# A change to a kernel

A Trainium2 kernel in raw Bass. Each change is traced through the code before it is run; then its result is given, and at the end why.

## The inputs

From the reference program:

~~~python
D_MODEL = 1024
BATCH = 1
SEQ = 1024
DEPTH = 2
GRID_W = 64
CTX_LEN = 256
HEAD_DIM = 64
ROPE_THETA = 10000.0
NORM_EPS = 1e-6
Q_BLOCK = 128
MIX_WIDTH = D_MODEL
A_HEADS = (MIX_WIDTH // 2) // (2 * HEAD_DIM)
A_QK = A_HEADS * 2 * HEAD_DIM
A_VDIM = 2 * HEAD_DIM
A_WIDTH = A_HEADS * A_VDIM
B_HEADS = (MIX_WIDTH // 2) // HEAD_DIM
B_WIDTH = B_HEADS * HEAD_DIM
NA_ROWS = 8
NA_COLS = 16
EVEN_IN = 2 * A_QK + A_WIDTH + 3 * B_WIDTH
C_HEADS = (MIX_WIDTH // 2) // HEAD_DIM
C_KV_HEADS = 2
C_REP = C_HEADS // C_KV_HEADS
C_Q = C_HEADS * HEAD_DIM
C_KV = C_KV_HEADS * HEAD_DIM
WINDOW = 128
D_HEADDIM = 64
D_INNER = MIX_WIDTH // 2
D_HEADS = D_INNER // D_HEADDIM
D_GROUPS = 2
D_HPG = D_HEADS // D_GROUPS
D_STATE = 128
D_CONV = 5
D_XBC = D_INNER + 2 * D_GROUPS * D_STATE
SSD_CHUNK = 128
ODD_IN = C_Q + 2 * C_KV + D_XBC + D_INNER + 2 * D_HEADS
N_EXPERTS = 16
EXPERT_FF = D_MODEL
CAPACITY_FACTOR = 2
~~~

The reference program's inputs, by name, type and shape:

~~~text
x: float32 [1, 1024, 1024]
c: float32 [1, 1024]
ctx: float32 [1, 256, 1024]
c_ctx: float32 [1024]
l0_w_mod: float32 [1024, 6144]
l0_b_mod: float32 [6144]
l0_g_pre_mix: float32 [1024]
l0_g_post_mix: float32 [1024]
l0_g_pre_ffn: float32 [1024]
l0_g_post_ffn: float32 [1024]
l0_w_in: float32 [1024, 3072]
l0_w_out: float32 [1024, 1024]
l0_lam_q1: float32 [64]
l0_lam_k1: float32 [64]
l0_lam_q2: float32 [64]
l0_lam_k2: float32 [64]
l0_subln_g: float32 [128]
l0_rpb: float32 [8, 15, 31]
l0_w_router: float32 [1024, 16]
l0_w_gate: float32 [16, 1024, 1024]
l0_w_up: float32 [16, 1024, 1024]
l0_w_down: float32 [16, 1024, 1024]
l1_w_mod: float32 [1024, 6144]
l1_b_mod: float32 [6144]
l1_g_pre_mix: float32 [1024]
l1_g_post_mix: float32 [1024]
l1_g_pre_ffn: float32 [1024]
l1_g_post_ffn: float32 [1024]
l1_w_in: float32 [1024, 2320]
l1_w_out: float32 [1024, 1024]
l1_sinks: float32 [8]
l1_conv_w: float32 [5, 1, 1024]
l1_conv_b: float32 [1024]
l1_a_log_f: float32 [8]
l1_a_log_b: float32 [8]
l1_dt_bias_f: float32 [8]
l1_dt_bias_b: float32 [8]
l1_d_skip: float32 [8]
l1_gnorm_g: float32 [512]
l1_w_router: float32 [1024, 16]
l1_w_gate: float32 [16, 1024, 1024]
l1_w_up: float32 [16, 1024, 1024]
l1_w_down: float32 [16, 1024, 1024]
~~~

## The kernel

This version passes the check below. Parts that the changes do not touch are left out, as marked.

~~~python
from contextlib import ExitStack
import math
import concourse.bass as bass
from concourse import mybir
F32 = mybir.dt.float32
I32 = mybir.dt.int32
U32 = mybir.dt.uint32
ALU = mybir.AluOpType
ACT = mybir.ActivationFunctionType
AX = mybir.AxisListType
P = 128
BANK = 512
D = 1024
KD = D // P
SEQ, CTX = 1024, 256
NTX, NTC = SEQ // P, CTX // P
# ... lines 17 to 20 left out
E = 16
CAPX, CAPC = 2 * SEQ // E, 2 * CTX // E
HD = 64
START = 1
# ... lines 25 to 53 left out
    def sb(self, name, shape, dt=F32):
        return self.stack.enter_context(self.nc.sbuf_tensor(f"{self.name}_{name}", shape, dt))
    def ps(self, name, shape, dt=F32):
        return self.stack.enter_context(self.nc.psum_tensor(f"{self.name}_{name}_ps", shape, dt))
# ... lines 58 to 74 left out
    def sb(self, name, shape, dt=F32):
        return self.stack.enter_context(self.nc.sbuf_tensor(f"{self.name}_{name}", shape, dt, side=self.side))
# ... lines 77 to 83 left out
        self.eng, self.sem, self.before, self.base, self.n = eng, sem, 0, 0, 0
# ... lines 85 to 89 left out
        self.before, self.n, self.per = self.before + self.n, 0, per
# ... lines 91 to 95 left out
def after(eng, sem, value):
    if not isinstance(value, int) or value > 0:
        eng.wait_ge(sem, START + value)
# ... lines 99 to 111 left out
    HALF = NT // 2
    ORDER = [half * (NT // 2) + p for p in range(NT // 2) for half in range(2)]
# ... lines 114 to 125 left out
    def load(self, sp):
        for i in range(2):
            sp.dma_start(self.xt[:, i], self.rows(self.ORDER[i])).then_inc(self.xt_in[i], 16)
        sp.dma_start(self.g[:], columns(self.g_pre)).then_inc(self.g_in, 16)
        sp.dma_start(self.w[:, 0], self.w_rows[:, :, 0:BANK]).then_inc(self.w_sem[0], 16)
        for i in range(2, self.SLOTS):
            sp.dma_start(self.xt[:, i], self.rows(self.ORDER[i])).then_inc(self.xt_in[i], 16)
# ... lines 133 to 135 left out
        cond = st.sb("cond", [P, 2, KD])
        gate = K.gate
        w = st.sb("w", [P, KD, THIRD])
        bias = st.sb("bias", [P, BANK])
        rows = st.sb("rows", [P, BANK])
        acc = st.ps("acc", [P, BANK])
        cond_in, bias_in, exp_done, silu_done, acc_done, rows_done, stored, step = (
            st.sem(n) for n in ("cond_in", "bias_in", "exp_done", "silu_done", "acc_done", "rows_done", "stored", "step"))
        w_in = [st.sem(f"w_in{k}") for k in range(KD)]
# ... lines 145 to 185 left out
        self.nc, self.rest, self.acc, self.gate = nc, rest, acc, K.gate
# ... lines 187 to 189 left out
        self.rows = st.sb("mod_rows", [P, len(rest), BANK])
        self.bias_in, self.multiplied, self.added, self.stored = (st.sem("mod_" + n) for n in ("bias_in", "multiplied", "added", "stored"))
        self.w_in = [st.sem(f"mod_w_in{s}") for s in range(self.SLOTS)]
    def load(self, eng, n):
        a, k = divmod(n, KD)
        if n >= self.SLOTS:
            eng.wait_ge(self.multiplied, START + n - self.SLOTS + 1)
        eng.dma_start(self.w[:, n % self.SLOTS, :], self.rest[a][0][k * P:(k + 1) * P, :]).then_inc(self.w_in[n % self.SLOTS], 16)
# ... lines 198 to 201 left out
    def multiply(self, pe, n):
        a, k = divmod(n, KD)
        pe.wait_ge(self.w_in[n % self.SLOTS], START + 16 * (n // self.SLOTS + 1))
        if k == 0 and a >= 1:
            pe.wait_ge(self.added, START + GROUPS * a)
        for j in range(GROUPS):
            mm = self.nc.tensor.matmul(self.acc[strip(j), :], self.gate[:, :, k], self.w[:, n % self.SLOTS, j * BANK:(j + 1) * BANK],
                                       start=(k == 0), stop=(k == KD - 1))
        mm.then_inc(self.multiplied, 1)
# ... lines 211 to 227 left out
        sb, sem = self.sb, self.sem
# ... lines 229 to 236 left out
        self.rows = proj.rearrange("(t p) n -> p t n", p=P)
# ... lines 238 to 257 left out
        which, tiles = self.PREP[at]
# ... lines 259 to 266 left out
        which, tiles = self.PREP[at]
        act.wait_ge(self.t_done, START + at + 1)
        to = (self.qT, self.kT)[which][0][:, tiles[0] * P:(tiles[-1] + 1) * P]
        self.nc.scalar.activation(to, T[at % 2][:, 0:len(tiles), :].rearrange("p a b -> p (a b)"), ACT.Copy,
                                  scale=SCALE if which == 0 else 1.0).then_inc(self.t_out, 1)
def project(nc, K, begun, following, res, mod, w_in, proj, window_bias):
    ROUNDS = w_in.shape[1] // BANK
    SLOTS, ORDER, PAIRS = ProjectAhead.SLOTS, ProjectAhead.ORDER, ProjectAhead.HALF
    HALF, COLS = KD // 2, BANK // 2
    BLOCKS = ROUNDS * PAIRS
    STEPS = 7
    TURNED = (BLOCKS - 6, 6)
    xt, w, g, xt_in, w_sem = begun.xt, begun.w, begun.g, begun.xt_in, begun.w_sem
    with Stage(nc, "proj0") as st:
        xn = st.sb("xn", [P, 2, D])
        sq = st.sb("sq", [P, D])
        ms = st.sb("ms", [P, NT])
# ... lines 284 to 286 left out
        rows = st.sb("rows", [P, 3, HALF, PAIRS * P])
        cols = st.sb("cols", [P, 2, 3, HALF, COLS])
        kept = st.sb("kept", [P, 3, COLS])
        ob = st.sb("ob", [P, 2, 2, BANK])
        tp = [[st.ps(f"tp{s}{h}", [P, 4, P]) for h in range(2)] for s in range(2)]
        X = [st.ps(f"x{s}", [P, BANK]) for s in range(2)]
        Z, W = st.ps("z", [P, BANK]), st.ps("w", [P, BANK])
        T = tp[0]
# ... lines 295 to 304 left out
        left, right = slice(0, COLS), slice(COLS, BANK)
        upper, lower = slice(0, HALF), slice(HALF, KD)
        def tokens(p, half):
            t = half * PAIRS + p
            return slice(t * P, (t + 1) * P)
# ... lines 310 to 365 left out
                def keep(b):
                    act.wait_ge(mm_done, START + b * STEPS + 1)
                    after(act, dve_out, 3 * b)
                    nc.scalar.activation(kept[:, 0], X[b % 2][:, left], ACT.Copy).then_inc(act_out, 1)
                    act.wait_ge(mm_done, START + b * STEPS + 2)
                    nc.scalar.activation(kept[:, 1], Z[:, left], ACT.Copy).then_inc(act_out, 1)
                    act.wait_ge(mm_done, START + b * STEPS + 3)
                    nc.scalar.activation(kept[:, 2], X[b % 2][:, left], ACT.Copy).then_inc(act_out, 1)
                def last_quarter(b):
                    i, p = divmod(b, PAIRS)
                    act.wait_ge(mm_done, START + b * STEPS + STEPS)
                    if b >= 2:
                        act.wait_ge(stored[b % 2], START + 32 * (b // 2))
                    nc.scalar.activation(ob[:, b % 2, 1, left], X[b % 2][:, left], ACT.Copy).then_inc(act_out, 1)
                    act.wait_ge(dve_out, START + 3 * b + 3)
                    act.dma_start(proj[tokens(p, 0), i * BANK:(i + 1) * BANK], ob[:, b % 2, 0]).then_inc(stored[b % 2], 16)
                    act.wait_ge(act_out, START + 4 * b + 4)
                    act.dma_start(proj[tokens(p, 1), i * BANK:(i + 1) * BANK], ob[:, b % 2, 1]).then_inc(stored[b % 2], 16)
# ... lines 384 to 466 left out
                def column_sums(i):
                    s = i % 2
                    b11, b12, b21, b22 = (w[:, s, k, c] for k in (upper, lower) for c in (left, right))
                    dve.wait_ge(w_sem[s], START + 16 * (i // 2 + 1))
                    after(dve, mm_done, (i - 1) * PAIRS * STEPS)
                    link(nc.vector.tensor_tensor(cols[:, s, 0], b12, b11, ALU.subtract))
                    nc.vector.tensor_tensor(b12, b22, b12, ALU.subtract)
                    link(nc.vector.tensor_tensor(cols[:, s, 1], b22, cols[:, s, 0], ALU.subtract))
                    link(nc.vector.tensor_tensor(cols[:, s, 2], b21, cols[:, s, 1], ALU.subtract))
                    dve.sem_inc(cols_done, 1)
# ... lines 477 to 535 left out
        self.gate = stack.enter_context(nc.sbuf_tensor("cond_gate", [P, 2, KD], F32))
# ... lines 537 to 551 left out
    to = dst[:].rearrange("p t (n two) -> p t n two", two=2)
# ... lines 553 to 558 left out
def differential_attention(nc, K, first, following, proj, layer_idx, out, rest):
# ... lines 560 to 571 left out
        first, n = (0, NT) if t < NTX else (NTX, NTC)
        return [list(range(j, min(j + 4, first + n))) for j in range(first, first + n, 4)]
    PREP = first.PREP
# ... lines 575 to 581 left out
    with Stage(nc, "attn_a") as st:
# ... lines 583 to 592 left out
        sq = st.sb("sq", [P, 2, P])
        ms = st.sb("ms", [P, 2, NT])
# ... lines 595 to 598 left out
        sums = st.sb("sums", [P, SLOTS, 2])
# ... lines 600 to 602 left out
        T = [st.ps(f"t{s}", [P, 4, P]) for s in range(2)]
        O = st.ps("o", [P, BANK])
        const_in, rope_done, t_done, t_out, q_in, k_in = first.const_in, first.rope_done, first.t_done, first.t_out, first.q_in, first.k_in
        (s_done, r_done, c_done, a_done, o_done, o_out, lam_sum, lam_exp, dve_step, pool_step) = (st.sem(n) for n in (
            "s_done r_done c_done a_done o_done o_out lam_sum lam_exp dve_step pool_step").split())
# ... lines 608 to 613 left out
        rows = first.rows
        with nc.Block() as block:
# ... lines 616 to 670 left out
            def _(act):
# ... lines 672 to 679 left out
                def exp(n, m):
                    s, w = n % SLOTS, keys(n % NT)[1]
                    act.wait_ge(copied[m], START + chunk_at[n + 1])
                    if n >= SLOTS:
                        act.wait_ge(c_done, START + n - SLOTS + 1)
                    nc.scalar.activation(e[:, s, m, 0:w], e[:, s, m, 0:w], ACT.Exp, bias=nmx[:, s, m:m + 1], scale=-1.0,
                                         accum_out=sums[:, s, m:m + 1]).then_inc(exp_done[m], 1)
# ... lines 687 to 690 left out
                def output(n):
# ... lines 692 to 697 left out
                    nc.scalar.activation(sq[:, n % 2], O[:, 0:P], ACT.Square, scale=r[:, n % 4, 0:1],
                                         accum_out=ms[:, h % 2, t:t + 1]).then_inc(o_out, 1)
# ... lines 700 to 866 left out
class WindowBias:
# ... lines 868 to 871 left out
        self.zeroed, self.cleared, self.spread_done, self.masked, self.step = (
            st.sem(n) for n in ("zeroed", "cleared", "spread_done", "masked", "bias_step"))
# ... lines 874 to 876 left out
    def spread(self, sp):
# ... lines 878 to 888 left out
        def load(h):
            if h >= 2:
                sp.wait_ge(self.win_out[h % 2], START + 16 * (h // 2))
            sp.dma_start(self.win[:, h % 2].rearrange("w (b c) -> w b c", c=GRID), skew[:, h * 15:(h + 1) * 15, 15:15 + GRID]).then_inc(self.win_in[h % 2], 16)
# ... lines 893 to 902 left out
        link = Link(pool, self.step)
        link(nc.gpsimd.memset(mask[:], 0.0))
        link(nc.gpsimd.affine_select(out=mask[:, 0:48], in_=mask[:, 0:48], compare_op=ALU.is_ge, fill=NEG,
                                     base=8, pattern=[[1, 48]], channel_multiplier=-1))
        link(nc.gpsimd.affine_select(out=mask[:, 16:64], in_=mask[:, 16:64], compare_op=ALU.is_ge, fill=NEG,
                                     base=7 - 16, pattern=[[-1, 48]], channel_multiplier=1))
# ... lines 909 to 919 left out
        self.rows = proj.rearrange("(t p) n -> p t n", p=P)
# ... lines 921 to 927 left out
        self.turned = self.sb("turned", [P, KD // 2, queries])
        self.from_turned = range(4, 8) if n == 0 else range(0, 4)
        self.from_rows = range(0, 4) if n == 0 else range(4, 8)
        self.now = [k for k in range(KD) if n == 1 or k != 3]
        self.w = {k: self.sb(f"w{k}", [P, D]) for k in self.now}
        self.w_in = self.sem("w_in")
# ... lines 934 to 943 left out
def local_attention(nc, K, kind, proj, lines=None, sinks=None, first=None, following=None):
    near = kind == "near"
    PAIRS = 4
    NL = 5 if near else 3
    W = NL * P + CTX
# ... lines 949 to 965 left out
    def chunks(t):
        first, end = span(t)
# ... lines 968 to 980 left out
    PREP = Q_PREP + K_PREP if near else Q_PREP
# ... lines 982 to 995 left out
    with Stage(nc, "attn_" + kind) as st:
# ... lines 997 to 1009 left out
        sums = st.sb("sums", [P, SLOTS, 2])
# ... lines 1011 to 1013 left out
        T = [st.ps(f"tr{s}", [P, 4, P]) for s in range(3)]
        O = st.ps("o", [P, 2, 2, P])
        (ready, s_done, r_done, rw_done, t_done, o_done, o_out, pool_step, dve_step, const_in) = (st.sem(n) for n in (
            "ready s_done r_done rw_done t_done o_done o_out pool_step dve_step const_in").split())
# ... lines 1018 to 1022 left out
        rows = proj.rearrange("(t p) n -> p t n", p=P)
# ... lines 1024 to 1049 left out
        with nc.Block() as block:
# ... lines 1051 to 1137 left out
            def turned(eng, n, j):
# ... lines 1139 to 1142 left out
            def _(act):
                def exp(n, m):
                    s, (first, end) = n % SLOTS, span(tile(n))
                    act.wait_ge(copied[m], START + chunk_at[n + 1])
                    if n >= SLOTS:
                        act.wait_ge(r_done, START + n - SLOTS + 1)
                    if not near:
                        act.wait_ge(sunk, START + n + 1)
                        end = W + 1
                    nc.scalar.activation(e[:, s, m, first:end], e[:, s, m, first:end], ACT.Exp, bias=nmx[:, s, m:m + 1], scale=-1.0,
                                         accum_out=sums[:, s, m:m + 1]).then_inc(exp_done[m], 1)
# ... lines 1154 to 1254 left out
            def _(pe):
# ... lines 1256 to 1269 left out
                def score(n, j):
                    i, t = n // NQ, tile(n)
                    at, (c, w) = chunk_at[n] + j, chunks(t)[j]
                    if n % NQ == 0 and j == 0:
                        for s in range(2):
                            after(pe, t_out[s], turned_by(s, prepared(i)))
# ... lines 1276 to 1302 left out
                def turn_factor(n):
                    pe.wait_ge(rw_done, START + n + 1)
                    if n >= 1:
                        pe.wait_ge(o_out, START + n)
                    nc.tensor.transpose(O[:, n % 2, 1, :], rw[:, n % 4].rearrange("p m c -> p (m c)"), K.ident[:])
                for at, (which, tiles) in enumerate(FIRST):
                    prepare(0, which, tiles, at)
                for n in range(AHEAD):
                    for j in range(len(chunks(tile(n)))):
                        score(n, j)
                for n in range(ITEMS):
                    ahead = n + AHEAD
                    todo = list(range(len(chunks(tile(ahead))))) if ahead < ITEMS else []
# ... lines 1316 to 1322 left out
                    turn_factor(n)
                    for which, tiles in prep_of(n):
                        prepare(n // NQ + 1, which, tiles, turn_at[n + 1] - 1)
                    for j in range(turns):
                        weigh_values(n, j)
# ... lines 1328 to 1333 stand in the diff
        for k in w_late:
# ... lines 1335 to 1341 stand in the diff
        hT = st.sb("hT", [P, KD, P])
        sq = st.sb("sq", [P, D])
        gpost = st.sb("gpost", [P, D])
        gate = st.sb("gate", [P, 2, D])
        g = st.sb("g", [P, KD])
        shift = st.sb("shift", [P, 2, KD])
        gain = st.sb("gain", [P, 2, KD])
        ms = st.sb("ms", [P, 2, 2])
        rs = st.sb("rs", [P, 2, 2])
        nmx = st.sb("nmx", [P, 1])
        ex = st.sb("ex", [P, E])
        es = st.sb("es", [P, 1])
# ... lines 1354 to 1380 stand in the diff
                    sp.dma_start(xr[:, slot, :], res[at, :]).then_inc(x_in[slot], 16)
                load(0)
                load(1)
                for k in w_late:
                    first.load_chunk(sp, k, w[k], late_in)
                for c in range(conds):
                    sp.dma_start(gate[:, c, :], row(mod[c, 2 * D:3 * D], D)).then_inc(vec_in, 16)
                    sp.dma_start(shift[:, c, :], columns(mod[c, 3 * D:4 * D])).then_inc(vec_in, 16)
                    sp.dma_start(gain[:, c, :], columns(mod[c, 4 * D:5 * D])).then_inc(vec_in, 16)
                sp.dma_start(gpost[:], row(g_post, D)).then_inc(vec_in, 16)
                sp.dma_start(g[:], columns(g_pre)).then_inc(vec_in, 16)
# ... lines 1392 to 1400 stand in the diff
                link = Link(pool, pool_step)
                def rsqrt(n, which, done):
                    at = ms[:, n % 2, which:which + 1]
                    link(nc.gpsimd.tensor_tensor(at, at, K.eps[:, 0:1], ALU.add))
                    nc.gpsimd.tensor_tensor(rs[:, n % 2, which:which + 1], at, K.neg_half[:, 0:1], ALU.pow).then_inc(done, 1)
                for n in range(tiles):
                    pool.wait_ge(ms1, START + n + 1)
                    rsqrt(n, 0, rs1)
                    pool.wait_ge(ms2, START + n + 1)
# ... lines 1410 to 1424 stand in the diff
                    nc.scalar.activation(xn[:, slot, :], xr[:, slot, :], ACT.Copy, scale=rs[:, slot, 1:2]).then_inc(xn_done, 1)
# ... lines 1426 to 1484 stand in the diff
                    pe.wait_ge(o_in[n % 2], START + 16 * (n // 2 + 1))
                    if n >= 1:
                        pe.wait_ge(o_out, START + n)
# ... lines 1488 to 1511 stand in the diff
                        pe.wait_ge(hv, START + n)
                        pe.wait_ge(ha, START + n)
                    for k in range(KD):
                        mm = nc.tensor.transpose(TX[k // 4][:, k % 4, :], xn[:, n % 2, k * P:(k + 1) * P], K.ident[:])
                    mm.then_inc(tx_done, 1)
                def logits(n):
                    if n == 0:
                        pe.wait_ge(wr_in, START + 16)
                    pe.wait_ge(hv, START + n + 1)
                    pe.wait_ge(ha, START + n + 1)
                    if n >= 1:
                        pe.wait_ge(af_done, START + n)
                    for k in range(KD):
                        mm = nc.tensor.matmul(L[:, 0:E], hT[:, k, :], wr[:, k, :], start=(k == 0), stop=(k == KD - 1))
                    mm.then_inc(l_done, 1)
                def turn_affinity(n):
# ... lines 1528 to 1551 stand in the diff
    def __init__(self, nc, st, K, with_ctx, affinity, bank):
        self.nc, self.K, self.with_ctx, self.affinity = nc, K, with_ctx, affinity
        self.lanes = (2 if with_ctx else 1) * self.LANES + E
        self.work = st.sb("work", [self.lanes, self.HALF])
        self.val = st.sb("val", [self.lanes, CAPX])
# ... lines 1557 to 1561 left out
        self.first = st.sb("first", [P, E])
# ... lines 1563 to 1570 left out
        self.bank = bank[:].rearrange("p a b -> p (a b)")[:, 0:4 * self.lanes].rearrange("p (a n) -> p a n", a=4)
        self.a_in, self.padded, self.sorted, self.turned, self.chosen, self.weighed = (
            st.sem(n) for n in ("a_in", "padded", "sorted", "turned", "chosen", "weighed"))
    def lane(self, group):
        return slice(group * self.LANES, group * self.LANES + E)
    def load(self, sp):
        sp.wait_ge(self.padded, START + 1)
        for h in range(2):
            sp.dma_start(self.work[self.lane(h), :], self.affinity[:, h * self.HALF:(h + 1) * self.HALF]).then_inc(self.a_in, 16)
        if self.with_ctx:
            sp.dma_start(self.work[self.lane(2), 0:CTX], self.affinity[:, SEQ:ROWS]).then_inc(self.a_in, 16)
    def begin(self, dve, link):
        link(self.nc.vector.memset(self.work[:], -1.0))
        dve.sem_inc(self.padded, 1)
        for j in range(4 if self.with_ctx else 0):
            link(self.nc.vector.memset(self.strip[j * CAPC:(j + 1) * CAPC, :], float(j)))
    def select(self, dve, link):
# ... lines 1588 to 1601 left out
        dve.sem_inc(self.sorted, 1)
        dve.wait_ge(self.turned, START + 1)
        t, bank = self.t, self.bank
        first, second = self.lane(0), self.lane(1)
        link(nc.vector.tensor_copy(t[:, 0, :], bank[:, 1, second]))
# ... lines 1607 to 1628 left out
class FrontAhead(Ahead):
# ... lines 1630 to 1636 left out
        self.gate, self.gpost = self.sb("gate", [P, 2, D]), self.sb("gpost", [P, D])
# ... lines 1638 to 1642 left out
        self.gate_in, self.vec_in, self.wk_in, self.cw_in, self.rate_in = (self.sem(n) for n in ("gate_in", "vec_in", "wk_in", "cw_in", "rate_in"))
        self.xt_in = [self.sem(f"xt_in{s}") for s in range(self.SLOTS)]
        self.w_sem = [self.sem(f"w_in{s}") for s in range(2)]
    def load(self, sp):
# ... lines 1647 to 1665 left out
class FinishAhead(Ahead):
# ... lines 1667 to 1670 left out
        self.gate, self.gpost = self.sb("gate", [P, D]), self.sb("gpost", [P, D])
        self.vec_in, self.x_in = self.sem("vec_in"), self.sem("x_in")
    def load(self, sp):
        sp.dma_start(self.gate[:], row(self.mod[0, 5 * D:6 * D], D)).then_inc(self.vec_in, 16)
        sp.dma_start(self.gpost[:], row(self.g_post, D)).then_inc(self.vec_in, 16)
        for t in range(NTX):
            sp.dma_start(self.x[:, t, :], self.res[t * P:(t + 1) * P, :]).then_inc(self.x_in, 16)
def experts(nc, name, K, with_ctx, affinity, normed, mod, g_pre, w_gate, w_up, w_down, moe, following, out=None):
    N = CAPX + (CAPC if with_ctx else 0)
    HALF = 4
    M_SLOTS = 4
# ... lines 1682 to 1684 left out
    with Stage(nc, name) as st:
# ... lines 1686 to 1701 left out
        Y = [st.ps(f"y{h}", [P, BANK]) for h in range(2)]
        conds = 2 if with_ctx else 1
# ... lines 1704 to 1711 left out
        if ends:
            m = st.sb("m", [P, M_SLOTS, D])
            sq = st.sb("sq", [P, D])
            ms = st.sb("ms", [P, NTX])
# ... lines 1716 to 1727 left out
        w_in = {n: [st.sem(f"{n}_in{h}") for h in range(2)] for n in ("wg", "wu", "wd")}
# ... lines 1729 to 1732 left out
        with nc.Block() as block:
# ... lines 1734 to 1842 left out
            def _(act):
                link = Link(act, act_step)
                def transposed(e):
                    act.wait_ge(tp_done, START + e + 1)
                    for k in range(4, KD):
                        a = nc.scalar.activation(xT[:, k, 0:CAPX], TP[1][:, k - 4, :], ACT.Identity, bias=shift[:, 0, k:k + 1],
                                                 scale=gain[:, 0, k:k + 1])
# ... lines 1850 to 1871 left out
                if ends:
# ... lines 1873 to 1879 left out
                    for h in range(2):
                        act.wait_ge(row_done, START + h + 1)
                        nc.scalar.activation(sq[:, h * BANK:(h + 1) * BANK], y[:, h * BANK:(h + 1) * BANK], ACT.Square, scale=D ** -0.5,
                                             accum_out=last_ms[:, h:h + 1]).then_inc(row_ms, 1)
            @block.vector
            def _(dve):
# ... lines 1886 to 1906 left out
                def gated_sum(t):
                    dve.wait_ge(m_in[t % M_SLOTS], START + 16 * (t // M_SLOTS + 1))
                    dve.wait_ge(ms_done, START + t + 1)
                    part = m[:, t % M_SLOTS, :]
# ... lines 1911 to 1923 left out
                if ends:
# ... lines 1925 to 1936 left out
                    for h in range(2):
                        part = slice(h * BANK, (h + 1) * BANK)
# ... lines 1939 to 1947 left out
            def _(pe):
# ... lines 1949 to 1952 left out
                def turn_rows(e):
                    pe.wait_ge(g_done, e * IX + IX)
                    for k in range(KD):
                        mm = nc.tensor.transpose(TP[k // 4][:, k % 4, :], xg[:, k * P:(k + 1) * P], K.ident[:])
                    if with_ctx:
                        for k in range(KD):
                            mm = nc.tensor.transpose(TC[:, k, :], xc[:, k * P:(k + 1) * P], K.ident[0:CAPC, 0:CAPC])
                    mm.then_inc(tp_done, 1)
# ... lines 1961 to 2007 left out
HEADS_D, GROUPS_D = 8, 2
INNER = HEADS_D * HD
# ... lines 2010 to 2013 left out
SCAN_STEPS = 2 * NT
def conv_column(t):
    return t * P if t < NTX else XLEN + (t - NTX) * P
class Kept:
    def __init__(self, nc, stack):
        def sb(name, shape):
            return stack.enter_context(nc.sbuf_tensor(f"kept_{name}", shape, F32))
# ... lines 2021 to 2026 left out
def front(nc, K, kept, first, res, proj, moe):
# ... lines 2028 to 2033 left out
    with Stage(nc, "front") as st:
        xt, g, shift, gain, gpost, gate, wk, w, cw = (
            first.xt, first.g, first.shift, first.gain, first.gpost, first.gate, first.wk, first.w, first.cw)
        gate_in, vec_in, wk_in, cw_in, xt_in, w_sem = first.gate_in, first.vec_in, first.wk_in, first.cw_in, first.xt_in, first.w_sem
# ... lines 2038 to 2040 left out
        ms = st.sb("ms", [P, NT])
# ... lines 2042 to 2048 left out
        sq = acc[:, 0:D]
# ... lines 2050 to 2052 left out
        T = [tp[0][0], tp[0][1], tp[1][0]]
# ... lines 2054 to 2060 left out
        with nc.Block() as block:
            @block.sync
            def _(sp):
                def load(t):
                    s = t % SLOTS
                    if t >= SLOTS:
                        sp.wait_ge(xn_done, START + t - SLOTS + 1)
                    sp.dma_start(mt[:, s], moe[t * P:(t + 1) * P, :]).then_inc(m_in[s], 16)
                    if t >= SLOTS:
                        sp.wait_ge(x_out[s], START + 16 * (t // SLOTS))
                        sp.dma_start(xt[:, s], res[t * P:(t + 1) * P, :]).then_inc(xt_in[s], 16)
# ... lines 2072 to 2084 left out
            def _(pool):
# ... lines 2086 to 2093 left out
                def gated(t):
                    s = t % SLOTS
                    pool.wait_ge(m_in[s], START + 16 * (t // SLOTS + 1))
                    if t == 1:
                        pool.wait_ge(gate_done, START + 2)
                    if t >= 2:
                        pool.wait_ge(ms_done, START + t - 1)
                    nc.gpsimd.tensor_tensor(mg[:, t % 2], mt[:, s], gate[:, t // NTX, :], ALU.mult).then_inc(m_done, 1)
# ... lines 2102 to 2116 left out
            def _(act):
# ... lines 2118 to 2161 left out
                def turned(c):
# ... lines 2163 to 2301 left out
    each, half, GW = H8 // GROUPS_D, INNER // GROUPS_D, INNER // GROUPS_D
    STEPS = SCAN_STEPS
# ... lines 2304 to 2347 left out
        sq = st.sb("sq", [P, GW])
        ms = st.sb("ms", [P, NTX, GROUPS_D])
        o = st.sb("o", [P, 2, INNER])
        CR = st.ps("cr", [P, H8, P])
        ST, OF, YD, F = (st.ps(n, [P, BANK]) for n in ("st", "of", "yd", "f"))
# ... lines 2353 to 2360 left out
        w_sem, k_in, q_out, o_out = ([st.sem(f"{n}{s}") for s in range(2)] for n in ("w_in", "k_in", "q_out", "o_out"))
# ... lines 2362 to 2499 left out
                def scaled(n):
                    d, t = place(n)
                    link(nc.vector.tensor_tensor(xdt[:, d], by_head(kept.xb[:, t, 0:INNER]), per_head(rate(dt, n)), ALU.mult))
# ... lines 2503 to 2637 left out
    affinity = dram("affinity", (E, ROWS))
# ... lines 2639 to 2703 left out
~~~

## The check

Each version is built for the chip and then run in the instruction-level simulator with its race detector on. The run must end, and the outputs must be finite and agree with the reference within bounds. A version can fail by a data race, a semaphore race, a deadlock, NaN or inf, wrong values, a read of memory that it has not written, or a refusal by the build. The simulator fills memory that was never written with NaN and refuses most reads of bytes that still belong to an earlier tile. The race detector takes semaphore waits and drains, with what follows from them, as order. Queue order serves between TensorE's matmuls and transposes, except in the row-tile case below; on another engine it does not order a compute instruction's write after an earlier compute instruction's read, whatever the distance. It also counts as data races, when nothing orders them, two engines on one PSUM bank and 32-partition quadrant, reads included; two matmuls from different row tiles of one tiling mode into one bank and quadrant; and two Pool instructions in which different Q7 cores both read or both write the same 16 partitions, the cores being counted from each operand's start partition. A wait on an engine's compute instruction covers its earlier compute instructions. Most reads of SBUF or PSUM bytes last written under another tensor's name are refused, padding included.

## Change 1, to the kernel above

~~~diff
--- before.py
+++ after.py
@@ -1328,6 +1328,11 @@
 def mix_out(nc, name, K, first, tiles, mixed, mod, g_post, g_pre, res, normed, affinity):
     HALF = KD // 2
     ROWS0 = first.from_rows[0] * P
+    STEPS = 7
+    PAIRS = tiles // 2
+    SEQUENCE = [t for p in range(NTX // 2) for t in (p, p + NTX // 2)] + list(range(NTX, tiles))
+    ORDER = list(first.from_turned) + list(first.from_rows)
+    left, right = slice(0, BANK), slice(BANK, D)
     with Stage(nc, name) as st:
         turned, w, w_in = first.turned, dict(first.w), first.w_in
         w_late = [k for k in range(KD) if k not in w]
@@ -1335,7 +1340,11 @@
             w[k] = st.sb(f"w{k}", [P, D])
         wr = st.sb("wr", [P, KD, E])
         ot = st.sb("ot", [P, 2, HALF * P])
-        oT = st.sb("oT", [P, 2, HALF, P])
+        oT = st.sb("oT", [P, 4, HALF, P])
+        cols = st.sb("cols", [P, 3, HALF, BANK])
+        sums = st.sb("sums", [P, 2, 3, HALF, P])
+        part = st.sb("part", [P, 3, BANK])
+        y = st.sb("y", [P, 4, D])
         xr = st.sb("xr", [P, 2, D])
         tmp = st.sb("tmp", [P, D])
         xn = st.sb("xn", [P, 2, D])
@@ -1354,27 +1363,30 @@
         af = st.sb("af", [E, 2, P])
         TO = st.ps("to", [P, HALF, P])
         TX = [st.ps(f"tx{h}", [P, 4, P]) for h in range(2)]
-        Y = [st.ps(f"y{s}", [P, 2, BANK]) for s in range(2)]
+        X = [st.ps(f"x{s}", [P, BANK]) for s in range(2)]
+        Z, W = st.ps("z", [P, BANK]), st.ps("w", [P, BANK])
         L = st.ps("l", [P, BANK])
-        (wr_in, late_in, vec_in, vec_done, to_done, o_out, y_done, ms1, rs1, r_done, x_done, ms2, rs2, xn_done, tx_done, hv, ha,
+        (wr_in, late_in, vec_in, vec_done, to_done, o_out, mm_done, act_out, dve_out, cols_done, sums_done, ms1, rs1, r_done, x_done, ms2, rs2, xn_done, tx_done, hv, ha,
          l_done, mx_done, ex_done, aff_done, at_done, af_done, dve_step, pool_step) = (st.sem(n) for n in (
-             "wr_in late_in vec_in vec_done to_done o_out y_done ms1 rs1 r_done x_done ms2 rs2 xn_done tx_done hv ha "
+             "wr_in late_in vec_in vec_done to_done o_out mm_done act_out dve_out cols_done sums_done ms1 rs1 r_done x_done ms2 rs2 xn_done tx_done hv ha "
              "l_done mx_done ex_done aff_done at_done af_done dve_step pool_step").split())
         o_in, x_in, x_out, n_out, a_out = ([st.sem(f"{n}{s}") for s in range(2)] for n in ("o_in", "x_in", "x_out", "n_out", "a_out"))
         conds = 2 if tiles == NT else 1
         A = L
         def cond_of(n):
-            return n // NTX
+            return SEQUENCE[n] // NTX
+        def tokens(n):
+            return slice(SEQUENCE[n] * P, (SEQUENCE[n] + 1) * P)
         with nc.Block() as block:
             @block.sync
             def _(sp):
                 def load(n):
-                    slot, at = n % 2, slice(n * P, (n + 1) * P)
+                    slot, at = n % 2, tokens(n)
                     if n >= 2:
                         sp.wait_ge(to_done, START + n - 1)
                     sp.dma_start(ot[:, slot, :], mixed[at, ROWS0:ROWS0 + HALF * P]).then_inc(o_in[slot], 16)
                 def load_residual(n):
-                    slot, at = n % 2, slice(n * P, (n + 1) * P)
+                    slot, at = n % 2, tokens(n)
                     if n >= 2:
                         sp.wait_ge(xn_done, START + n - 1)
                         sp.wait_ge(x_out[slot], START + 16 * (n // 2))
@@ -1392,9 +1404,12 @@
                 load_residual(0)
                 sp.dma_start(wr[:], first.w_router.rearrange("(k p) n -> p k n", p=P)).then_inc(wr_in, 16)
                 load_residual(1)
+                load(2)
+                load(3)
                 for n in range(2, tiles):
-                    load(n)
                     load_residual(n)
+                    if n + 2 < tiles:
+                        load(n + 2)
                 st.renew(sp)
             @block.gpsimd
             def _(pool):
@@ -1410,15 +1425,28 @@
                     rsqrt(n, 1, rs2)
             @block.scalar
             def _(act):
-                act.wait_ge(vec_done, START + conds * 2)
-                for n in range(tiles):
-                    slot, cond, at = n % 2, cond_of(n), slice(n * P, (n + 1) * P)
-                    act.wait_ge(y_done, START + n + 1)
-                    nc.scalar.activation(sq[:], Y[slot][:].rearrange("p a b -> p (a b)"), ACT.Square, scale=D ** -0.5,
-                                         accum_out=ms[:, slot, 0:1]).then_inc(ms1, 1)
+                def keep(p, i, bank, step):
+                    act.wait_ge(mm_done, START + STEPS * p + step + 1)
+                    after(act, dve_out, 3 * p)
+                    nc.scalar.activation(part[:, i], bank[:], ACT.Copy).then_inc(act_out, 1)
+                def last_quarter(p):
+                    n = 2 * p + 1
+                    act.wait_ge(mm_done, START + STEPS * (p + 1))
+                    if n >= 4:
+                        act.wait_ge(r_done, START + n - 3)
+                        act.wait_ge(ms1, START + n - 3)
+                    nc.scalar.activation(y[:, n % 4, left], X[p % 2][:], ACT.Copy).then_inc(act_out, 1)
+                def square_y(n):
+                    p, c = divmod(n, 2)
+                    act.wait_ge(dve_out, START + 3 * p + 2 + c)
+                    if c:
+                        act.wait_ge(act_out, START + 4 * (p + 1))
+                    nc.scalar.activation(sq[:], y[:, n % 4], ACT.Square, scale=D ** -0.5, accum_out=ms[:, n % 2, 0:1]).then_inc(ms1, 1)
+                def square_x(n):
                     act.wait_ge(x_done, START + n + 1)
-                    nc.scalar.activation(sq[:], xr[:, slot, :], ACT.Square, scale=D ** -0.5,
-                                         accum_out=ms[:, slot, 1:2]).then_inc(ms2, 1)
+                    nc.scalar.activation(sq[:], xr[:, n % 2, :], ACT.Square, scale=D ** -0.5, accum_out=ms[:, n % 2, 1:2]).then_inc(ms2, 1)
+                def scaled(n):
+                    slot, at = n % 2, tokens(n)
                     act.wait_ge(rs2, START + n + 1)
                     if n >= 2:
                         act.wait_ge(n_out[slot], START + 16 * (n // 2))
@@ -1426,59 +1454,175 @@
                     act.wait_ge(xn_done, START + n + 1)
                     act.dma_start(res[at, :], xr[:, slot, :]).then_inc(x_out[slot], 16)
                     act.dma_start(normed[at, :], xn[:, slot, :]).then_inc(n_out[slot], 16)
+                def turned_normed(n):
+                    cond = cond_of(n)
+                    if n == 0:
+                        act.wait_ge(vec_done, START + conds * 2)
                     act.wait_ge(tx_done, START + n + 1)
                     for k in range(4, KD):
                         a = nc.scalar.activation(hT[:, k, :], TX[1][:, k - 4, :], ACT.Identity, bias=shift[:, cond, k:k + 1],
                                                  scale=gain[:, cond, k:k + 1])
                     a.then_inc(ha, 1)
+                def exp(n):
                     act.wait_ge(mx_done, START + n + 1)
                     nc.scalar.activation(ex[:], L[:, 0:E], ACT.Exp, bias=nmx[:], accum_out=es[:]).then_inc(ex_done, 1)
+                def store_affinity(n):
                     act.wait_ge(af_done, START + n + 1)
-                    act.dma_start(affinity[:, at], af[:, slot, :]).then_inc(a_out[slot], 16)
+                    act.dma_start(affinity[:, tokens(n)], af[:, n % 2, :]).then_inc(a_out[n % 2], 16)
+                for p in range(PAIRS):
+                    a, c = 2 * p - 2, 2 * p - 1
+                    if p:
+                        square_y(c)
+                        square_x(c)
+                    keep(p, 0, X[p % 2], 0)
+                    if p:
+                        turned_normed(a)
+                        scaled(c)
+                        exp(a)
+                    keep(p, 1, Z, 2)
+                    if p:
+                        store_affinity(a)
+                        turned_normed(c)
+                    keep(p, 2, X[p % 2], 3)
+                    if p:
+                        exp(c)
+                    square_y(a + 2)
+                    if p:
+                        store_affinity(c)
+                    square_x(a + 2)
+                    last_quarter(p)
+                    scaled(a + 2)
+                a, c = tiles - 2, tiles - 1
+                square_y(c)
+                turned_normed(a)
+                square_x(c)
+                scaled(c)
+                exp(a)
+                store_affinity(a)
+                turned_normed(c)
+                exp(c)
+                store_affinity(c)
                 for slot in range(2):
                     for stored in (x_out, n_out, a_out):
                         act.wait_ge(stored[slot], START + 16 * tiles // 2)
             @block.vector
             def _(dve):
                 link = Link(dve, dve_step)
+                top, low = [w[k] for k in ORDER[:HALF]], [w[k] for k in ORDER[HALF:]]
                 def turned_rows(n):
                     dve.wait_ge(to_done, START + n + 1)
-                    if n >= 2:
-                        dve.wait_ge(y_done, START + n - 1)
-                    nc.vector.tensor_copy(oT[:, n % 2], TO[:]).then_inc(o_out, 1)
-                def tail(n):
-                    slot, cond = n % 2, cond_of(n)
-                    dve.wait_ge(ms1, START + n + 1)
-                    nc.vector.tensor_tensor(tmp[:], Y[slot][:].rearrange("p a b -> p (a b)"), gate[:, cond, :], ALU.mult).then_inc(r_done, 1)
+                    if n >= 4:
+                        dve.wait_ge(mm_done, START + STEPS * (n // 2 - 1))
+                    link(nc.vector.tensor_copy(oT[:, n % 4], TO[:]))
+                    dve.sem_inc(o_out, 1)
+                def row_sums(p):
+                    a, c = tokens(2 * p), tokens(2 * p + 1)
+                    a11, a21, a12, a22 = turned[:, :, a], turned[:, :, c], oT[:, 2 * p % 4], oT[:, (2 * p + 1) % 4]
+                    if p >= 2:
+                        dve.wait_ge(mm_done, START + STEPS * (p - 1))
+                    link(nc.vector.tensor_tensor(sums[:, p % 2, 0], a21, a22, ALU.add))
+                    link(nc.vector.tensor_tensor(a21, a11, a21, ALU.subtract))
+                    link(nc.vector.tensor_tensor(sums[:, p % 2, 1], sums[:, p % 2, 0], a11, ALU.subtract))
+                    link(nc.vector.tensor_tensor(sums[:, p % 2, 2], a12, sums[:, p % 2, 1], ALU.subtract))
+                    dve.sem_inc(sums_done, 1)
+                def column_sums(which):
+                    for j in range(HALF):
+                        b11, b12, b21, b22 = top[j][:, left], top[j][:, right], low[j][:, left], low[j][:, right]
+                        if which == 0:
+                            link(nc.vector.tensor_tensor(cols[:, 0, j], b12, b11, ALU.subtract))
+                        elif which == 1:
+                            link(nc.vector.tensor_tensor(cols[:, 1, j], b22, cols[:, 0, j], ALU.subtract))
+                        elif which == 2:
+                            link(nc.vector.tensor_tensor(b12, b22, b12, ALU.subtract))
+                        else:
+                            link(nc.vector.tensor_tensor(cols[:, 2, j], b21, cols[:, 1, j], ALU.subtract))
+                    dve.sem_inc(cols_done, 1)
+                def quarter(p, n, cols_of, bank, step, i, kept):
+                    if n >= 4:
+                        dve.wait_ge(ms1, START + n - 3)
+                        dve.wait_ge(r_done, START + n - 3)
+                    dve.wait_ge(mm_done, START + STEPS * p + step + 1)
+                    dve.wait_ge(act_out, START + 4 * p + kept)
+                    nc.vector.tensor_tensor(y[:, n % 4, cols_of], bank[:], part[:, i], ALU.add).then_inc(dve_out, 1)
+                def gated(n):
+                    p, c = divmod(n, 2)
+                    dve.wait_ge(dve_out, START + 3 * p + 2 + c)
+                    if c:
+                        dve.wait_ge(act_out, START + 4 * (p + 1))
+                    if n >= 1:
+                        dve.wait_ge(x_done, START + n)
+                    nc.vector.tensor_tensor(tmp[:], y[:, n % 4], gate[:, cond_of(n), :], ALU.mult).then_inc(r_done, 1)
+                def summed(n):
+                    slot = n % 2
                     dve.wait_ge(r_done, START + n + 1)
                     dve.wait_ge(rs1, START + n + 1)
                     dve.wait_ge(x_in[slot], START + 16 * (n // 2 + 1))
                     nc.vector.scalar_tensor_tensor(xr[:, slot, :], tmp[:], rs[:, slot, 0:1], xr[:, slot, :], ALU.mult, ALU.add).then_inc(x_done, 1)
+                def turned_normed(n):
+                    cond = cond_of(n)
                     dve.wait_ge(tx_done, START + n + 1)
                     for k in range(4):
                         v = nc.vector.tensor_scalar(hT[:, k, :], TX[0][:, k, :], gain[:, cond, k:k + 1], shift[:, cond, k:k + 1],
                                                     ALU.mult, ALU.add)
                     v.then_inc(hv, 1)
+                def affinities(n):
                     dve.wait_ge(l_done, START + n + 1)
                     nc.vector.tensor_reduce(nmx[:], L[:, 0:E], AX.X, ALU.max, negate=True).then_inc(mx_done, 1)
                     dve.wait_ge(ex_done, START + n + 1)
                     link(nc.vector.reciprocal(es[:], es[:]))
                     nc.vector.tensor_scalar(ex[:], ex[:], es[:], None, ALU.mult).then_inc(aff_done, 1)
+                def turned_affinity(n):
                     dve.wait_ge(at_done, START + n + 1)
                     if n >= 2:
-                        dve.wait_ge(a_out[slot], START + 16 * (n // 2))
-                    nc.vector.tensor_copy(af[:, slot, :], A[0:E, P:2 * P]).then_inc(af_done, 1)
+                        dve.wait_ge(a_out[n % 2], START + 16 * (n // 2))
+                    nc.vector.tensor_copy(af[:, n % 2, :], A[0:E, P:2 * P]).then_inc(af_done, 1)
+                dve.wait_ge(w_in, START + 16 * (7 if w_late else 12))
+                column_sums(0)
                 turned_rows(0)
+                turned_rows(1)
+                row_sums(0)
+                if w_late:
+                    dve.wait_ge(late_in, START + 16)
+                column_sums(1)
+                column_sums(2)
+                column_sums(3)
                 dve.wait_ge(vec_in, START + 16 * (3 * conds + 2))
                 for c in range(conds):
                     nc.vector.scalar_tensor_tensor(gain[:, c, :], gain[:, c, :], 1.0, g[:], ALU.add, ALU.mult).then_inc(vec_done, 1)
                     nc.vector.tensor_tensor(gate[:, c, :], gate[:, c, :], gpost[:], ALU.mult).then_inc(vec_done, 1)
                 dve.wait_ge(vec_done, START + conds * 2)
-                turned_rows(1)
-                for n in range(tiles):
-                    if n + 2 < tiles:
-                        turned_rows(n + 2)
-                    tail(n)
+                for p in range(PAIRS):
+                    a, c = 2 * p - 2, 2 * p - 1
+                    if p:
+                        gated(c)
+                        summed(c)
+                        turned_normed(a)
+                    quarter(p, 2 * p, left, W, 1, 0, 1)
+                    if p:
+                        affinities(a)
+                        turned_affinity(a)
+                        turned_normed(c)
+                        affinities(c)
+                    quarter(p, 2 * p, right, Z, 4, 2, 3)
+                    if p:
+                        turned_affinity(c)
+                    if p + 1 < PAIRS:
+                        turned_rows(2 * p + 2)
+                    gated(2 * p)
+                    quarter(p, 2 * p + 1, right, X[p % 2], 5, 1, 3)
+                    summed(2 * p)
+                    if p + 1 < PAIRS:
+                        turned_rows(2 * p + 3)
+                        row_sums(p + 1)
+                a, c = tiles - 2, tiles - 1
+                gated(c)
+                turned_normed(a)
+                summed(c)
+                affinities(a)
+                turned_affinity(a)
+                turned_normed(c)
+                affinities(c)
+                turned_affinity(c)
             @block.tensor
             def _(pe):
                 def turn_rows(n):
@@ -1488,24 +1632,52 @@
                     for k in range(HALF):
                         mm = nc.tensor.transpose(TO[:, k, :], ot[:, n % 2, k * P:(k + 1) * P], K.ident[:])
                     mm.then_inc(to_done, 1)
-                ORDER = list(first.from_turned) + list(first.from_rows)
-                def multiply(n, half, chunks):
-                    slot = n % 2
-                    for j in chunks:
-                        k = ORDER[j]
-                        if j == 0 and half == 0:
-                            if n >= 2:
-                                pe.wait_ge(r_done, START + n - 1)
-                        if n == 0 and half == 0 and j == 0:
+                def step(p, i):
+                    a, c, x = tokens(2 * p), tokens(2 * p + 1), X[p % 2]
+                    rows_a, rows_c = oT[:, 2 * p % 4], oT[:, (2 * p + 1) % 4]
+                    top, low = [w[k] for k in ORDER[:HALF]], [w[k] for k in ORDER[HALF:]]
+                    if i == 0:
+                        if p == 0:
                             pe.wait_ge(w_in, START + 16 * (7 if w_late else 12))
-                        if n == 0 and half == 0 and k in w_late:
+                        if p >= 2:
+                            pe.wait_ge(act_out, START + 4 * (p - 1))
+                        to, by, at = x, [turned[:, j, a] for j in range(HALF)], [top[j][:, left] for j in range(HALF)]
+                    elif i == 1:
+                        if p == 0 and w_late:
                             pe.wait_ge(late_in, START + 16)
-                        if j == HALF and half == 0:
-                            pe.wait_ge(o_out, START + n + 1)
-                        rows = turned[:, j, n * P:(n + 1) * P] if j < HALF else oT[:, slot, j - HALF, :]
-                        mm = nc.tensor.matmul(Y[slot][:, half, :], rows, w[k][:, half * BANK:(half + 1) * BANK], start=(j == 0), stop=(j == KD - 1))
-                    if half == 1 and j == KD - 1:
-                        mm.then_inc(y_done, 1)
+                        pe.wait_ge(o_out, START + 2 * p + 1)
+                        if p:
+                            pe.wait_ge(dve_out, START + 3 * (p - 1) + 1)
+                        to, by, at = W, [rows_a[:, j, :] for j in range(HALF)], [low[j][:, left] for j in range(HALF)]
+                    elif i == 2:
+                        if p == 0:
+                            pe.wait_ge(cols_done, START + 1)
+                        pe.wait_ge(sums_done, START + p + 1)
+                        if p:
+                            pe.wait_ge(dve_out, START + 3 * (p - 1) + 2)
+                        to, by, at = Z, [sums[:, p % 2, 0, j, :] for j in range(HALF)], [cols[:, 0, j, :] for j in range(HALF)]
+                    elif i == 3:
+                        if p == 0:
+                            pe.wait_ge(cols_done, START + 2)
+                        pe.wait_ge(act_out, START + 4 * p + 1)
+                        to, by, at = x, [sums[:, p % 2, 1, j, :] for j in range(HALF)], [cols[:, 1, j, :] for j in range(HALF)]
+                    elif i == 4:
+                        pe.wait_ge(act_out, START + 4 * p + 2)
+                        to, by, at = Z, [sums[:, p % 2, 2, j, :] for j in range(HALF)], [low[j][:, right] for j in range(HALF)]
+                    elif i == 5:
+                        if p == 0:
+                            pe.wait_ge(cols_done, START + 3)
+                        pe.wait_ge(act_out, START + 4 * p + 3)
+                        to, by, at = x, [turned[:, j, c] for j in range(HALF)], [top[j][:, right] for j in range(HALF)]
+                    else:
+                        if p == 0:
+                            pe.wait_ge(cols_done, START + 4)
+                        pe.wait_ge(dve_out, START + 3 * p + 3)
+                        to, by, at = x, [rows_c[:, j, :] for j in range(HALF)], [cols[:, 2, j, :] for j in range(HALF)]
+                    for j in range(HALF):
+                        mm = nc.tensor.matmul(to[:], by[j], at[j], start=(j == 0 and i in (0, 1, 2)), stop=(j == HALF - 1 and i in (1, 4, 6)),
+                                              skip_group_check=True)
+                    mm.then_inc(mm_done, 1)
                 def turn_normed(n):
                     pe.wait_ge(xn_done, START + n + 1)
                     if n >= 1:
@@ -1528,24 +1700,36 @@
                     pe.wait_ge(aff_done, START + n + 1)
                     nc.tensor.transpose(A[0:E, P:2 * P], ex[:], K.ident[:]).then_inc(at_done, 1)
                 turn_rows(0)
-                multiply(0, 0, range(HALF))
-                turn_rows(1)
-                multiply(0, 0, range(HALF, KD))
-                multiply(0, 1, range(KD))
-                for n in range(1, tiles):
-                    multiply(n, 0, range(HALF))
-                    if n + 1 < tiles:
-                        turn_rows(n + 1)
-                    multiply(n, 0, range(HALF, KD))
-                    multiply(n, 1, range(0, KD // 2))
-                    turn_normed(n - 1)
-                    multiply(n, 1, range(KD // 2, KD - 1))
-                    logits(n - 1)
-                    multiply(n, 1, range(KD - 1, KD))
-                    turn_affinity(n - 1)
-                turn_normed(tiles - 1)
-                logits(tiles - 1)
-                turn_affinity(tiles - 1)
+                for p in range(PAIRS):
+                    a, c = 2 * p - 2, 2 * p - 1
+                    step(p, 0)
+                    if p:
+                        turn_normed(a)
+                    else:
+                        turn_rows(1)
+                    step(p, 1)
+                    if p:
+                        logits(a)
+                    step(p, 2)
+                    if p:
+                        turn_affinity(a)
+                        turn_normed(c)
+                    step(p, 3)
+                    if p:
+                        logits(c)
+                    step(p, 4)
+                    if p:
+                        turn_affinity(c)
+                    if p + 1 < PAIRS:
+                        turn_rows(2 * p + 2)
+                    step(p, 5)
+                    if p + 1 < PAIRS:
+                        turn_rows(2 * p + 3)
+                    step(p, 6)
+                for n in (tiles - 2, tiles - 1):
+                    turn_normed(n)
+                    logits(n)
+                    turn_affinity(n)
 class Choice:
     HALF = SEQ // 2
     LANES = 32
~~~

### Trace

1. Hunks in order.
 - Head: adds STEPS=7, PAIRS, SEQUENCE, ORDER and `left`/`right`.
 - Buffers: oT grows to 4 slots; `cols`, `sums`, `part` and `y` are new.
 - PSUM: Y (4 banks) becomes X0, X1, Z, W. Semaphore y_done goes; mm_done, act_out, dve_out, cols_done and sums_done come.
 - SP: tokens follow SEQUENCE and `load` runs two tiles ahead.
 - ACT: split into keep, last_quarter, square_y, square_x, scaled and others.
 - DVE: column and row sums, quarters, reordered tail.
 - PE: seven product steps per pair of tiles.

2. Space. PSUM: TO 1, TX 2, X 2, Z, W, L = 8 banks, as before. SBUF per partition in KiB: turned 20 at 1280 queries, w 32, ot 4, oT 8, cols 24, sums 12, part 6, y 16, xr 8, tmp 4, xn 8, hT 4, sq 4, gpost 4, gate 8, small ones about 2. That is about 164 against roughly 208 usable. Tensors alive elsewhere are left out, so the total cannot be formed, but some 44 KiB remain.

3. Algebra. Let a11=turned[a], a21=turned[c], a12=oT[a], a22=oT[c], with b from top/low and left/right. `cols` 0 = b12-b11 = T1, `cols` 1 = b22-T1 = T2, b12 becomes b22-b12 = T3, `cols` 2 = b21-T2. S1=a21+a22, a21 becomes S3=a11-a21, S2=S1-a11, S4=a12-S2.
 - Step 0: X = a11·b11; part 0 keeps it. Step 1: W = a12·b21. W + part 0 is the left half of row a: correct.
 - Step 2: Z = S1·T1, kept in part 1. Step 3: X += S2·T2, kept in part 2. Step 4: Z += S4·b22. Z + part 2 is C12: correct.
 - Step 5: X += S3·T3. X + part 1 is C22. Step 6: X += a22·(b21-T2), which is C21, taken by last_quarter into `left`. Correct.

4. Accumulation flags. `start` is set only for i 0, 1, 2 at j=0, once each for X, W and Z. Steps 3, 5, 6 and 4 then add onto set bits. The three groups lie in different banks, so no clear hits another group; the Trainium skill's PSUM page makes a clear cover the whole bank. A synchronised mid-group read is allowed by the same page.

5. In-place sums. Is b12 overwritten before its readers? Which 0 reads it and is linked before which 2. PE reads top right only at step 5, after `cols_done` START+3, and the call order 0,1,2,3 matches counts 1 to 4. With w_late=[3], ORDER[:4] is 4..7, so which 0 needs only the early chunks; `late_in` is awaited before which 1. a21 is overwritten after S1 reads it, and PE reaches turned[c] only in step 5, past `sums_done` START+p+1 taken in step 2. When n==1 DVE waits `w_in` 12·16 first, the count PE used for the loaded operands.

6. X, Z, W traffic. Pair 0: step 0 gives mm_done 1, keep gives act_out 1; step 3 waits for 1, step 4 for 2, step 5 for 3. Step 6 waits dve_out 3, so DVE has finished with X before PE writes again. last_quarter waits mm_done 7. Pair 1 step 1 waits dve_out 1 (W free), step 2 waits 2 (Z free). Pair 2 step 0 waits act_out 4: last_quarter(0) has emptied X0. Pair 4 waits act_out 12, covering pair 2. No two engines share a bank at once.

7. part and y reuse. keep(p) waits dve_out 3p, so all three quarters of p-1 have read. The quarters wait act_out 4p+1, 4p+3, 4p+3, covering parts 0, 2, 1. y[n%4]: its old readers are square_y(n-4) and gated(n-4); both quarter and last_quarter wait ms1 and r_done START+n-3. Readers of odd n wait dve_out 3p+3 and act_out 4(p+1); even n wait dve_out 3p+2. Each is the exact count.

8. oT and sums. Tile 4 overwrites slot 0: turned_rows(4) waits mm_done 7, all of pair 0; row_sums(0) on DVE was linked. sums slot 0 at p=2 waits mm_done 7 as well. o_out rises only after link, and steps 1 and 6 follow o_out and sums_done.

9. The y_done and r_done waits that went guarded Y and oT; steps 6 to 8 replace them. The `vec_done` wait moved to turned_normed(0), the first ACT use of gain and shift.

10. Shared scratch. sq: square_x(c) waits x_done, which needs rs1 and so square_y(c); the next square_y follows scaled, which waits rs2. tmp: gated(n) waits x_done n. ms and rs slots: square_x(n-1) waited x_done n, after rs1 n was consumed; ms2 follows scaled(n-2). xn: does scaled(a+2) overwrite what PE transposes? turned_normed(a) waited tx_done a+1 earlier in the same pair; the tail does it as well. hT, ex, es and L: each turned_normed and exp of tile n follows store_affinity(n-1) on ACT, or turned_affinity(n-1) on DVE.

11. Deadlock, pair p=1 (a=0, c=1).
 - PE: step 0, turn_normed(0) needs scaled(0), the end of ACT pair 0. Step 1, logits(0) needs both turned_normed(0).
 - ACT reaches it after square_y(1), square_x(1), keep 0. These need DVE gated(1) and summed(1), which precede any pair-1 product.
 - DVE quarter W needs step 1 and keep 0; affinities(0) needs logits(0) and exp(0), which follows scaled(1). Step 2 then turn_affinity(0), turn_normed(1); step 3; logits(1).
 - ACT keep 1, store_affinity(0), turned_normed(1), keep 2, exp(1) meet these in order. DVE affinities(1) precedes quarter Z, while PE step 4 waits only act_out 6. turn_affinity(1) follows it. The circle stays open.

12. Loads. load(4) stands behind load_residual(2), which needs scaled(0); turn_rows(4) is in pair 1, later. load(5) stands behind load_residual(3), needing scaled(1), done on ACT before keep 1 of pair 1, while turn_rows(5) comes after step 5. load(2) and load(3) need to_done 1 and 2, both before pair 0's turn_rows(2). In pair 0, turn_rows(3) needs o_out 3, given by turned_rows(2), which DVE runs before quarter X. The last pair (p=4 with 10 tiles) skips turning rows; its tail handles tiles 8 and 9 on three engines in matching order.

13. Indices and operands. SEQUENCE is 0,4,1,5,2,6,3,7 and then 8,9; both tiles of a pair share a cond. Final waits of 16·tiles//2 match tiles/2 stores per slot. Each quarter has one PSUM input and all operands start at partition 0.

14. Weighing. No fault was found. The riskiest access is DVE's read of X between steps 5 and 6, closed by `pe.wait_ge(dve_out, START + 3 * p + 3)`. What remains is unseen space, and fp32 rounding of the seven-product form reaching the router's choice. The forecast is that the version passes.

Verdict before the run: it passes the check (chance of passing: 82 in 100).

### Result

The version passed the check. It also gave the right result on a Trainium2 chip.

## Why change 1 passed

A near version deadlocked:

~~~text
DeadlockException: Deadlock detected!
simulate(): machine quiescent with 20 timeline(s) still parked — deadlock:
  core 0 I-10064: parked on SemWait { wait: SyncWait { sync_type: semaphore, id: 135, ant_name: Some("signal36"), wait_mode: sem_ge_imm, wait_value: Some(2), wait_reg: None }, receive_overhead_ns: 0 }
  core 0 I-10178: parked on SemWait { wait: SyncWait { sync_type: semaphore, id: 119, ant_name: Some("signal20"), wait_mode: sem_ge_imm, wait_value: Some(3), wait_reg: None }, receive_overhead_ns: 35 }
[cut]
~~~

From that version to this one:

~~~diff
--- before.py
+++ after.py
@@ -1405,7 +1405,10 @@
                 sp.dma_start(wr[:], first.w_router.rearrange("(k p) n -> p k n", p=P)).then_inc(wr_in, 16)
                 load_residual(1)
+                load(2)
+                load(3)
                 for n in range(2, tiles):
-                    load(n)
                     load_residual(n)
+                    if n + 2 < tiles:
+                        load(n + 2)
                 st.renew(sp)
             @block.gpsimd
~~~

The easiest place to break was the sync queue's order of loads. In pair 0, PE runs `turn_rows(3)` before `step(p, 6)`, so tile 3 must be loaded before `scaled(0)`. The lines `load(2)` and `load(3)`, placed before the loop, do that: they wait only for `to_done` START + 1 and START + 2, which `turn_rows(0)` and `turn_rows(1)` give.

The near version issued `load(3)` after `load_residual(2)`. That waits `xn_done` START + 1, which the activation in `scaled(0)` gives. On ACT `scaled(0)` follows `last_quarter(0)`, which waits `mm_done` START + 7, from step 6. PE cannot reach step 6, because `turn_rows(3)` waits `o_in[1]` for `load(3)`: a circle over SP, ACT and PE.

Its message shows a semaphore wait for 2, likely this `xn_done` wait, since START is 1. The wait for 3 fits Pool's `ms1` at tile 1. The signals are not mapped to names, so neither match is certain. The rule, that an instruction behind a blocked wait on its queue is not issued, comes from the code and the message together.

In the new loop `load(n + 2)` stands behind `load_residual(n)`, and tiles 4 and 5 are turned only in pair 1, after `scaled(0)` and `scaled(1)` can run.

The trace in hindsight. The forecast was right. Step 12 decided it: it found that `load(2)` and `load(3)` need only `to_done` 1 and 2, and that `load(4)` and `load(5)` stand behind residual waits. The near version hung at tile 3, whose load stood behind such a wait.

Step 11 has one false clause, about `square_y(1)`, `square_x(1)` and keep 0: "These need DVE gated(1) and summed(1)". Of the three only `square_x(1)` needs them, through `x_done`. `square_y(1)` needs `dve_out` START + 3 and `act_out` START + 4, both from pair 0, and `summed(1)` itself waits for it through `rs1`. Keep 0 of pair 1 needs `mm_done` START + 8, from step 0 of pair 1, and `dve_out` START + 3. PE issues that step 0 without needing `scaled(0)`, so the circle still stays open.

The other counts recount correctly, the 164 KiB sum and the seven products among them. Step 2 rested partly on left-out tensors. The result settles its space doubt and the rounding doubt of step 14, for the tested inputs.

To carry over. When a change makes one engine process tiles in pairs, check that every load needed within the first pair stands, on its issuing queue, ahead of any wait that only that pair's end can satisfy.
